# A change to a kernel

A Trainium2 kernel in raw Bass. Each change is traced through the code before it is run; then its result is given, and at the end why.

## The inputs

From the reference program:

~~~python
D_MODEL = 1024
BATCH = 1
SEQ = 1024
DEPTH = 1
CHUNK = 64
LEFT_CHUNKS = 8
BAND = LEFT_CHUNKS + 1
CONV_WIDTH = D_MODEL // 2
CONV_GROUP = 64
CONV_GROUPS = CONV_WIDTH // CONV_GROUP
CONV_K = 3
HEAD_DIM = 64
N_HEADS = (D_MODEL - CONV_WIDTH) // HEAD_DIM
ATTN_WIDTH = N_HEADS * HEAD_DIM
MIX_WIDTH = CONV_WIDTH + ATTN_WIDTH
IN_COLS = 3 * CONV_WIDTH + 3 * ATTN_WIDTH
REL_CLIP = 128
REL_TABLE = (CHUNK - 1) + REL_CLIP + 1
D_FF = 4 * D_MODEL
EPS = 1e-6
NEG_INF = -1e30
kernel_name = "hybrid_conv_chunkattn_block"
_drawn_inputs = setup_inputs
def setup_inputs(seed: int = 0) -> dict:
    key = jax.random.key(seed)
    ks = jax.random.split(key, 16)
    f32 = jnp.float32
    nrm = lambda k, shp, sc: jax.random.normal(k, shp, f32) * sc
    gain = lambda k, shp: 1.0 + 0.01 * jax.random.normal(k, shp, f32)
    return {
        "x": jax.random.normal(ks[0], (BATCH, SEQ, D_MODEL), f32),
        "norm_mix_g": gain(ks[1], (DEPTH, D_MODEL)),
        "w_in": nrm(ks[2], (DEPTH, D_MODEL, IN_COLS), D_MODEL ** -0.5),
        "conv_w": nrm(ks[3], (DEPTH, CONV_K, CONV_WIDTH), CONV_K ** -0.5),
        "conv_b": nrm(ks[4], (DEPTH, CONV_WIDTH), 0.01),
        "q_norm_g": gain(ks[5], (DEPTH, HEAD_DIM)),
        "k_norm_g": gain(ks[6], (DEPTH, HEAD_DIM)),
        "rel_bias": nrm(ks[7], (DEPTH, N_HEADS, REL_TABLE), 0.1),
        "conv_out_g": gain(ks[8], (DEPTH, CONV_WIDTH)),
        "attn_out_g": gain(ks[9], (DEPTH, ATTN_WIDTH)),
        "w_out": nrm(ks[10], (DEPTH, MIX_WIDTH, D_MODEL), MIX_WIDTH ** -0.5),
        "norm_mlp_g": gain(ks[11], (DEPTH, D_MODEL)),
        "w_mlp_in": nrm(ks[12], (DEPTH, D_MODEL, D_FF), D_MODEL ** -0.5),
        "w_mlp_out": nrm(ks[13], (DEPTH, D_FF, D_MODEL), D_FF ** -0.5),
    }
def setup_inputs(seed=0):
    import zlib
    import numpy as np
    out = dict(_drawn_inputs(seed))
    spreads = {}
    factors = {'norm_mix_g': 3.826,
     'conv_b': 64.0,
     'q_norm_g': 8.0,
     'k_norm_g': 8.0,
     'conv_out_g': 58.037,
     'attn_out_g': 56.689,
     'norm_mlp_g': 36.648,
     'rel_bias': 5.814}
    for name, (base, spread) in spreads.items():
        noise = np.random.default_rng([zlib.crc32(name.encode()), seed]).standard_normal(out[name].shape)
        drawn = base * np.exp(spread * noise) if base else spread * noise
        out[name] = __import__('jax').numpy.asarray(drawn.astype(out[name].dtype))
    for name, factor in factors.items():
        out[name] = (out[name] * factor).astype(out[name].dtype)
    return out
~~~

## The kernel

This version passes the check below. Parts that the changes do not touch are left out, as marked.

~~~python
import concourse.bass as bass
from concourse import mybir
from contextlib import ExitStack
F32 = mybir.dt.float32
F32R = mybir.dt.float32r
ALU = mybir.AluOpType
ACT = mybir.ActivationFunctionType
AX = mybir.AxisListType
P = 128
SEQ = 1024
DM = 1024
FF = 4 * DM
CHUNK = 64
LEFT = 8
CW = DM // 2
# ... lines 16 to 21 left out
NT = SEQ // P
KD = DM // P
HALF = 512
NH2 = SEQ // HALF
NPAIR = CW // P
PAIR = P // HD
MAXB = LEFT * CHUNK // P + 1
BANDW = MAXB * P
UNITS = NT * PAIR
# ... lines 31 to 35 left out
PASSES = ((0, 0), (0, 1), (1, 0))
HI, LO = 0, 1
CBASE = {"q": 3 * CW, "k": 4 * CW, "v": 5 * CW, "C": CW, "H": 2 * CW, "B": 0}
ORDER = ("q", "k", "v", "C", "H", "B")
NW = len(ORDER)
NSLOT = 3
def build(nc, x, norm_mix_g, w_in, conv_w, conv_b, q_norm_g, k_norm_g, rel_bias,
          conv_out_g, attn_out_g, w_out, norm_mlp_g, w_mlp_in, w_mlp_out, out):
    ctx = ExitStack()
    with ctx:
        BASE = 16512
        KB = 1024
        RA, RB, RC, RD, RE = (BASE + KB * o for o in (0, 64, 96, 128, 192))
        def plan(at):
            cur = [at]
# ... lines 51 to 58 left out
        actT = nc.alloc_sbuf_tensor_at("actT", [P, 2, KD, SEQ], F32R, offset=RA)
        xin = nc.alloc_sbuf_tensor_at("xin", [P, NT, DM], F32, offset=RB)
        ymix = nc.alloc_sbuf_tensor_at("ymix", [P, NT, KD, P], F32, offset=RB)
        put, top = plan(RB)
        w1 = put("w1", [P, 2, 2, KD, P], F32R)
# ... lines 64 to 78 left out
        wo = nc.alloc_sbuf_tensor_at("wo", [P, KD, 2, DM], F32R, offset=RD)
# ... lines 80 to 82 left out
        wsl = put("wsl", [P, NSLOT, 2, KD, P], F32R)
# ... lines 84 to 93 left out
        woraw = nc.alloc_sbuf_tensor_at("woraw", [P, 2 * KD, SEQ], F32, offset=RA)
# ... lines 95 to 98 left out
        raw = put("raw", [P, 2, KD * P], F32)
# ... lines 100 to 102 left out
        prm_all = put("prm_all", [P, 6, NPAIR], F32)
# ... lines 104 to 109 left out
        negm = put("negm", [P, UNITS], F32)
        esum = put("esum", [P, UNITS], F32)
# ... lines 112 to 116 left out
        def col(t):
            c = (t + NT // 2) % NT * P
            return slice(c, c + P)
        W0, W1_, W2_, CB, CG, AG = range(6)
        PJ = ctx.enter_context(nc.psum_tensor("PJ", [P, 2, HALF], F32))
        SC = ctx.enter_context(nc.psum_tensor("SC", [P, 2 * HALF], F32))
        PT = ctx.enter_context(nc.psum_tensor("PT", [P, 2 * HALF], F32))
        OB = ctx.enter_context(nc.psum_tensor("OB", [P, HALF], F32))
        SS = ctx.enter_context(nc.psum_tensor("SS", [P, HALF], F32))
        UP, UQ = OB[:, 0:2 * P].rearrange("p (b c) -> p b c", b=2), OB[:, 2 * P:4 * P]
        MM2BANK = [SC[:, 0:HALF], SC[:, HALF:2 * HALF], PT[:, 0:HALF], PT[:, HALF:2 * HALF], OB[:, :], SS[:, :]]
# ... lines 128 to 132 left out
        ssx_done sdx_done rsx_done xs_done tr_done xhi_done xlo_done junk_done
        whi_done w_ready proj_done ones_done vt_done sc_done pt_done pv_done us_done uq_done oq_done ot_done
# ... lines 135 to 137 left out
        wohi_done wo_ready ymhi_done ym_ready mix_done hadd_done
        mm1_done mm2_done relu_done hsq_done hhi_done hlo_done acc_done
        """.split()
        s = {n: ctx.enter_context(nc.semaphore(n)) for n in names}
        PRIMED = 3
# ... lines 143 to 147 left out
        wor_in = [ctx.enter_context(nc.semaphore(f"wor_in{i}")) for i in range(KD)]
# ... lines 149 to 154 left out
        N_B = NPAIR * NW
        RAW_B = N_B // 2
        G = 2 * NW
# ... lines 158 to 161 left out
        def _(sp):
            def load_in(it, w, more=0):
                cols = bass.ds(it * P + (CBASE[ORDER[w]] + more * P), P)
                sp.dma_start(raw_k[:, w % 2], w_in_t[:, :, cols]).then_inc(raw_in[w % 2], 16)
# ... lines 166 to 171 left out
            for i, g in enumerate((q_norm_g, k_norm_g)):
# ... lines 173 to 181 left out
            with sp.Fori(1, NPAIR) as nxt:
# ... lines 183 to 185 left out
            for w in range(2, NW):
                sp.wait_ge(s["w_ready"], (NPAIR - 1) * NW + w - 1)
                load_in(NPAIR - 1, w)
            sp.wait_ge(s["proj_done"], PRIMED + (NPAIR - 1) * G + 9)
            for k in range(KD):
# ... lines 191 to 218 left out
        def _(pool):
# ... lines 220 to 223 left out
            with pool.Fori(0, NPAIR) as it:
                for w in range(NW):
                    sl = w % NSLOT
                    pool.wait_ge(raw_in[w % 2], it * (NW // 2 * 16) + 16 * (w // 2 + 1))
                    wait_alone(pool, s["proj_done"], it * G + (PRIMED + (w + 1 if w >= NSLOT else w - 2)))
                    nc.gpsimd.tensor_copy(wsl[:, sl, HI], raw_k[:, w % 2]).then_inc(s["whi_done"], 1)
                    pool.wait_ge(s["whi_done"], it * NW + (w + 1))
                    nc.gpsimd.tensor_tensor(wsl[:, sl, LO], raw_k[:, w % 2], wsl[:, sl, HI].bitcast(F32),
                                            ALU.subtract).then_inc(s["w_ready"], 1)
            pool.wait_ge(s["tr_done"], NT + NT // 2)
            with pool.Fori(0, NFB) as b:
                for j, (kind, f) in enumerate(D_ORDER):
                    pool.wait_ge(raw_in[j % 2], b * (ND // 2 * 16) + 16 * (RAW_B + j // 2 + 1))
                    if kind == "w1":
                        wait_alone(pool, s["mm1_done"], b * (2 * FT) + (PRIMED + 2 * f - 2))
                        hi, lo, src = w1[:, f % 2, HI], w1[:, f % 2, LO], raw_k[:, j % 2]
                    else:
                        wait_alone(pool, s["mm2_done"], b * (2 * NT) + 1)
                        hi, lo, src = w2[:, HI, f], w2[:, LO, f], raw[:, j % 2, :]
                    nc.gpsimd.tensor_copy(hi, src).then_inc(s["whi_done"], 1)
                    pool.wait_ge(s["whi_done"], b * ND + (N_B + j + 1))
                    nc.gpsimd.tensor_tensor(lo, src, hi.bitcast(F32), ALU.subtract).then_inc(s["w_ready"], 1)
        GROUPS = (("q", 0), ("k", 0), ("v", 0), ("q", 1), ("k", 1), ("v", 1),
                  ("C", 0), ("H", 0), ("B", 0), ("C", 1), ("H", 1), ("B", 1))
        QKGROUP = (0, 1, 3, 4)
        TURN = (-1, 0, 2, 3, 4, 6)
        OTURN = (5, 9)
        LAST_OTURN = 7
# ... lines 252 to 258 stand in the diff
            return n % 2 if n < 4 else 2
        def keys(u):
            return min(u // 2 + 1, MAXB)
        def score_at(u):
            return P if keys(u) == MAXB else 0
        @block.scalar
        def _(act):
            act.sem_inc(s["ss_read"], 2)
            act.dma_start(rb[:, :], rel_bias[0]).then_inc(s["rel_in"], 16)
            act.wait_ge(s["masks_ok"], 3)
            act.activation(osd[:, 0:1], eps[:, 0:1], ACT.Sqrt).then_inc(s["act_warm"], 1)
            def x_stats(t):
                act.wait_ge(x_in[t], 16)
                if t:
                    act.wait_ge(s["ssx_done"], t)
                act.activation(junk[:, :], xin[:, t, :], ACT.Square, accum_out=ssx[:, t:t + 1]).then_inc(s["ssx_done"], 1)
# ... lines 275 to 277 left out
            def x_hi(t):
                act.wait_ge(s["tr_done"], t + 1)
                act.activation(actT[:, HI, :, t * P:(t + 1) * P],
                               (SC, PT)[t % 2][:, :].rearrange("p (k c) -> p k c", c=P), ACT.Copy).then_inc(s["xhi_done"], 1)
# ... lines 282 to 288 left out
            def take(it, n):
# ... lines 290 to 292 left out
                act.wait_ge(s["proj_done"], it * G + (PRIMED + g + 1))
                act.activation(zs[:, n % 2], PJ[:, g % 2], ACT.Copy).then_inc(s["zs_done"], 1)
                squares(it, n, PJ[:, g % 2])
            def deviation(it, n):
                act.wait_ge(s["ones_done"], it * 6 + (n + 1))
                act.activation(sq[:, zbuf(n)], SS[:, :], ACT.Sqrt, bias=eps[:, 0:1], scale=1.0 / HD).then_inc(s["ss_read"], 1)
            def qk_hi(it, n):
                act.wait_ge(s["zn_done"], it * 4 + (n + 1))
                act.activation((qT, kT)[n % 2][:, HI, half(n // 2)], zs[:, n % 2], ACT.Copy).then_inc(s["hi_done"], 1)
            def v_copy(it, n):
                g = 2 + 3 * n
                act.wait_ge(s["proj_done"], it * G + (PRIMED + g + 1))
                act.activation(vT[:, :], PJ[:, g % 2], ACT.Copy).then_inc(s["vcopy_done"], 1)
            def v_hi(it, n):
                act.wait_ge(s["vt_done"], it * 2 + (n + 1))
                act.activation(V[:, 4 * n:4 * n + 4, :, HI],
                               PT[:, HALF:SEQ].rearrange("p (t a d) -> p t a d", t=4, a=PAIR), ACT.Copy
                               ).then_inc(s["vhi_done"], 1)
            def c_copy(it, n):
                g = 6 + 3 * n
                act.wait_ge(s["proj_done"], it * G + (PRIMED + g + 1))
                if n:
                    act.wait_ge(s["u_done"], it * 2 + 1)
                act.activation(cs[:, :], PJ[:, g % 2], ACT.Copy).then_inc(s["cs_done"], 1)
            def exps(it, u):
                L = P * keys(u)
                act.wait_ge(s["sm_done"], it * UNITS + (u + 1))
                act.activation(prob[:, u % 2, 0:L], prob[:, u % 2, 0:L], ACT.Exp, bias=negm[:, u:u + 1], scale=-1.0,
                               accum_out=esum[:, u:u + 1]).then_inc(s["exp_done"], 1)
            def pt_hi(it, u):
                L = P * keys(u)
                act.wait_ge(s["pt_done"], it * UNITS + (u + 1))
                act.activation(pT[:, HI, 0:L], PT[:, 0:L], ACT.Copy).then_inc(s["pthi_done"], 1)
# ... lines 326 to 328 left out
            def o_store(it, g):
                act.wait_ge(s["ot_done"], it * 2 + (g + 1))
                act.activation(ymix[:, 4 * g:4 * g + 4, bass.ds(it + NPAIR, 1), :].rearrange("p t o c -> p t (o c)"),
                               SS[:, :].rearrange("p (t c) -> p t c", c=P), ACT.Copy,
# ... lines 333 to 343 left out
            def ym_hi(t):
                act.activation(actT[:, HI, :, col(t)], ymix[:, t], ACT.Copy).then_inc(s["ymhi_done"], 1)
            def wo_hi(k):
                act.wait_ge(wor_in[k], 16)
                act.activation(wo[:, k, HI, :].rearrange("p (a c) -> p a c", a=2), woraw[:, 2 * k:2 * k + 2, 0:HALF], ACT.Copy
                               ).then_inc(s["wohi_done"], 1)
            def iteration(it, last):
                exps(it, 0)
                for u in range(UNITS):
                    if u + 1 < UNITS:
# ... lines 354 to 357 left out
                    if u == 1:
                        deviation(it, 2)
# ... lines 360 to 362 left out
                        qk_hi(it, 2)
                        v_copy(it, 1)
                    if u == 4:
                        deviation(it, 3)
                        v_hi(it, 1)
                    if u == 5:
                        c_copy(it, 0)
                    if u == 6:
                        qk_hi(it, 3)
                    if u == 9:
                        act.wait_ge(s["y_done"], it * 2 + 1)
                        squares(it, 4, zs[:, 2])
                    if u == 10:
                        o_dev(it, 0)
                        c_copy(it, 1)
                    if u == 11:
# ... lines 379 to 391 stand in the diff
                    bias_load(it + 1)
                    qk_hi(it + 1, 0)
                    deviation(it + 1, 1)
                    o_dev(it, 1)
                    v_copy(it + 1, 0)
                    qk_hi(it + 1, 1)
# ... lines 398 to 409 stand in the diff
                    wo_hi(4)
                    o_store(it, 1)
                    act.wait_ge(s["znc_done"], 2 * NPAIR)
# ... lines 413 to 419 stand in the diff
            x_hi(NT - 2)
            x_hi(NT - 1)
            take(0, 1)
            deviation(0, 0)
            qk_hi(0, 0)
            deviation(0, 1)
            v_copy(0, 0)
            act.wait_ge(s["skew_out"], 16)
            bias_load(0)
            v_hi(0, 0)
            qk_hi(0, 1)
            with act.Fori(0, NPAIR - 1) as it:
                iteration(it, False)
            iteration(NPAIR - 1, True)
# ... lines 434 to 440 stand in the diff
                act.activation(ymix[:, t].rearrange("p k c -> p (k c)"), h[:, t, :], ACT.Square,
                               accum_out=ssx[:, t:t + 1]).then_inc(s["ssx_done"], 1)
                act.wait_ge(s["ssx_done"], NT + t + 1)
                act.activation(sdx[:, t:t + 1], ssx[:, t:t + 1], ACT.Sqrt, bias=eps[:, 0:1],
                               scale=1.0 / DM).then_inc(s["sdx_done"], 1)
                if t + 2 < NT:
                    ym_hi(t + 2)
                if t >= 1:
                    hn_hi(t - 1)
            hn_hi(NT - 1)
            with act.Fori(0, NFB) as b:
                def h_relu(g):
                    act.wait_ge(s["mm1_done"], b * (2 * FT) + (PRIMED + g + 1))
                    act.activation(relu[:, g % 2], PJ[:, g % 2], ACT.Relu).then_inc(s["relu_done"], 1)
                def h_hi(g):
                    act.wait_ge(s["hsq_done"], b * (2 * FT) + (g + 1))
                    act.activation(hid[:, HI, g // 2, half(1 - g % 2)], hsq[:, g % 2], ACT.Copy
# ... lines 458 to 462 left out
        def _(dve):
            vec = nc.vector
            vec.memset(eps[:, :], EPS).then_inc(s["masks_ok"], 1)
            vec.memset(bias[0:HD, :, BANDW - CHUNK:BANDW], NEG).then_inc(s["masks_ok"], 1)
            vec.memset(bias[HD:P, :, 0:CHUNK], NEG).then_inc(s["masks_ok"], 1)
            vec.memset(ones[:, :].bitcast(F32), 0.0).then_inc(s["mask_set"], 1)
            dve.wait_ge(s["mask_set"], 1)
            vec.memset(ones[0:HD, 0:HD].bitcast(F32), 1.0).then_inc(s["mask_set"], 1)
            vec.memset(ones[HD:P, HD:P].bitcast(F32), 1.0).then_inc(s["mask_set"], 1)
            flat = BANDW - CLIP
            dve.wait_ge(s["rel_in"], 16)
            vec.tensor_copy(rev[:, 0:flat], rb[:, NTAB - 1:NTAB].broadcast_to([NHEAD, flat])).then_inc(s["rev_built"], 1)
            vec.tensor_copy(rev[:, flat:flat + NTAB - 1], rb[:, NTAB - 2::-1]).then_inc(s["rev_built"], 1)
            vec.tensor_copy(rev[:, flat + NTAB - 1:REVW],
                            rb[:, 0:1].broadcast_to([NHEAD, REVW - flat - NTAB + 1])).then_inc(s["rev_built"], 1)
            def x_scale(t):
                dve.wait_ge(s["sdx_done"], t + 1)
                vec.reciprocal(rsx[:, t:t + 1], sdx[:, t:t + 1]).then_inc(s["rsx_done"], 1)
# ... lines 481 to 488 stand in the diff
                x_scale(t)
                if t >= 2:
                    dve.wait_ge(s["xhi_done"], t - 1)
                    lo_part(t - 2, slice((t - 2) * P, (t - 1) * P))
            def squares_lo(it, n):
                dve.wait_ge(s["sqh_done"], it * 6 + (n + 1))
                vec.tensor_tensor(sql[:, n % 2], sq[:, zbuf(n)], sqh[:, n % 2].bitcast(F32), ALU.subtract
                                  ).then_inc(s["sql_done"], 1)
            def inverse(it, n, part=None, extra=0):
                b = zbuf(n)
                c = slice(0, HALF) if part is None else slice(part * (HALF // 2), (part + 1) * (HALF // 2))
                if part != 1:
                    dve.wait_ge(s["ss_read"], it * 8 + (TURN[n] + 3 + extra))
                op = vec.reciprocal(sq[:, b, c], sq[:, b, c])
                if part != 0:
                    op.then_inc(s["rs_done" if n < 4 else "rsc_done"], 1)
# ... lines 505 to 508 left out
            def qk_lo(it, n):
                dst = (qT, kT)[n % 2]
                dve.wait_ge(s["hi_done"], it * 4 + (n + 1))
                vec.tensor_tensor(dst[:, LO, half(n // 2)], zs[:, n % 2], dst[:, HI, half(n // 2)].bitcast(F32),
                                  ALU.subtract).then_inc(s["qklo_done"], 1)
            def conv_gate(it, n):
                g = 7 + 3 * n
                dve.wait_ge(s["proj_done"], it * G + (PRIMED + g + 1))
                dve.wait_ge(s["cs_done"], it * 2 + (n + 1))
                dve.wait_ge(s["halo_done"], it * 2 + (n + 1))
                vec.tensor_tensor(ub[:, 2:HALF + 2], PJ[:, g % 2], cs[:, :], ALU.mult).then_inc(s["u_done"], 1)
            def conv_tap(it, n, i):
                z = zs[:, 2]
                if i == 0:
# ... lines 523 to 526 left out
                    vec.tensor_scalar(z, ub[:, 2:HALF + 2], prm[:, W2_:W2_ + 1], prm[:, CB:CB + 1], ALU.mult, ALU.add
                                      ).then_inc(s["t1_done"], 1)
                if i == 1:
                    dve.wait_ge(s["t1_done"], it * 2 + (n + 1))
                    vec.scalar_tensor_tensor(z, ub[:, 1:HALF + 1], prm[:, W1_:W1_ + 1], z, ALU.mult, ALU.add
                                             ).then_inc(s["t2_done"], 1)
                if i == 2:
                    dve.wait_ge(s["t2_done"], it * 2 + (n + 1))
                    vec.scalar_tensor_tensor(z, ub[:, 0:HALF], prm[:, W0:W0 + 1], z, ALU.mult, ALU.add
# ... lines 536 to 539 left out
            def conv_out(it, n):
                g = 8 + 3 * n
                dve.wait_ge(s["proj_done"], it * G + (PRIMED + g + 1))
                vec.tensor_tensor(zs[:, 2], PJ[:, g % 2], zs[:, 2], ALU.mult).then_inc(s["y_done"], 1)
            def conv_scale(it, n):
                dve.wait_ge(s["rsc_done"], it * 2 + (n + 1))
                vec.scalar_tensor_tensor(ymix[:, 4 * n:4 * n + 4, bass.ds(it, 1), :].rearrange("p t o c -> p t (o c)"),
                                         zs[:, 2].rearrange("p (t c) -> p t c", c=P), prm[:, CG:CG + 1],
                                         sq[:, 2].rearrange("p (t c) -> p t c", c=P), ALU.mult, ALU.mult
                                         ).then_inc(s["znc_done"], 1)
            def v_lo(it, n):
                dve.wait_ge(s["vhi_done"], it * 2 + (n + 1))
                t = slice(4 * n, 4 * n + 4)
                vec.tensor_tensor(V[:, t, :, LO], PT[:, HALF:SEQ].rearrange("p (t a d) -> p t a d", t=4, a=PAIR),
                                  V[:, t, :, HI].bitcast(F32), ALU.subtract).then_inc(s["vlo_done"], 1)
            def scores(it, u):
                L = P * keys(u)
                wait_alone(dve, s["sc_done"], it * UNITS + (u + 1))
                c0 = score_at(u)
                vec.tensor_tensor_reduce(out=prob[:, u % 2, 0:L], in0=SC[:, c0:c0 + L], in1=bias[:, u % 2, BANDW - L:BANDW],
                                         scale=-1.0, scalar=3.0e38, op0=ALU.add, op1=ALU.min,
                                         accum_out=negm[:, u:u + 1]).then_inc(s["sm_done"], 1)
            def pt_lo(it, u):
                L = P * keys(u)
                dve.wait_ge(s["pthi_done"], it * UNITS + (u + 1))
                vec.tensor_tensor(pT[:, LO, 0:L], PT[:, 0:L], pT[:, HI, 0:L].bitcast(F32), ALU.subtract
                                  ).then_inc(s["ptlo_done"], 1)
            def u_sum(it, u):
                dve.wait_ge(s["pv_done"], it * UNITS + (u + 1))
                if u >= 2:
                    dve.wait_ge(s["uq_done"], it * UNITS + (u - 1))
                vec.tensor_reduce(uT[:, u % 2], UP.rearrange("p b c -> p c b"), AX.X, ALU.add
                                  ).then_inc(s["us_done"], 1)
            og = on[:, :, :].rearrange("p g (u d) -> p g u d", d=HD)
            def o_sum(it, j):
                dve.wait_ge(s["uq_done"], it * UNITS + 2 * (j + 1))
                vec.tensor_reduce(og[:, j // 4, 2 * (j % 4):2 * (j % 4) + 2], UQ.rearrange("p (u a d) -> p u d a", u=2, a=2),
                                  AX.X, ALU.add).then_inc(s["oq_done"], 1)
            def per_unit(a):
                return a[:, :].rearrange("p (u o) -> p u o", o=1).broadcast_to([P, 8, HD])
            def o_scale(it, g):
                dve.wait_ge(s["exp_done"], it * UNITS + 8 * (g + 1))
                vec.reciprocal(orl[:, :], esum[:, 8 * g:8 * g + 8]).then_inc(s["rl_done"], 1)
                dve.wait_ge(s["rl_done"], it * 2 + (g + 1))
                dve.wait_ge(s["oq_done"], it * (UNITS // 2) + 4 * (g + 1))
                vec.tensor_tensor(og[:, g], og[:, g], per_unit(orl), ALU.mult).then_inc(s["osc_done"], 1)
                dve.wait_ge(s["osc_done"], it * 2 + (g + 1))
                vec.tensor_tensor(osq[:, :], on[:, g], on[:, g], ALU.mult).then_inc(s["osq_done"], 1)
                dve.wait_ge(s["osq_done"], it * 2 + (g + 1))
                vec.tensor_reduce(oss[:, :], osq[:, :].rearrange("p (u d) -> p u d", d=HD), AX.X, ALU.add
                                  ).then_inc(s["oss_done"], 1)
            def o_norm(it, g):
                dve.wait_ge(s["osd_done"], it * 2 + (g + 1))
                vec.reciprocal(ors[:, :], osd[:, :]).then_inc(s["ors_done"], 1)
                dve.wait_ge(s["ors_done"], it * 2 + (g + 1))
                vec.tensor_tensor(og[:, g], og[:, g], per_unit(ors), ALU.mult).then_inc(s["on_done"], 1)
            def ym_lo(t):
                dve.wait_ge(s["ymhi_done"], t + 1)
                vec.tensor_tensor(actT[:, LO, :, col(t)], ymix[:, t], actT[:, HI, :, col(t)].bitcast(F32), ALU.subtract
                                  ).then_inc(s["ym_ready"], 1)
            def wo_lo(k):
                dve.wait_ge(s["wohi_done"], k + 1)
                vec.tensor_tensor(wo[:, k, LO, :].rearrange("p (a c) -> p a c", a=2), woraw[:, 2 * k:2 * k + 2, 0:HALF],
# ... lines 603 to 609 stand in the diff
                    inverse(it, 2, 0)
                if at == "2a":
                    inverse(it, 2, 1)
                if at == "2b":
                    qk_scale(it, 2)
                    squares_lo(it, 3)
                if at == "3b":
                    qk_lo(it, 2)
                if at == "4b":
                    inverse(it, 3, 0)
                if at == "5a":
                    inverse(it, 3, 1)
                if at == "5b":
                    qk_scale(it, 3)
                    v_lo(it, 1)
                if at == "6b":
                    qk_lo(it, 3)
                if at == "7a":
                    conv_gate(it, 0)
                if at == "7b":
                    conv_tap(it, 0, 0)
                    conv_tap(it, 0, 1)
                if at == "8a":
                    conv_tap(it, 0, 2)
                if at == "9a":
                    conv_out(it, 0)
                if at == "9b":
                    o_scale(it, 0)
                if at == "10a":
                    squares_lo(it, 4)
                if at == "10b":
                    o_norm(it, 0)
                if at == "11b":
                    inverse(it, 4, 0)
                if at == "12a":
# ... lines 645 to 667 stand in the diff
                vec.memset(ub[:, 0:2], 0.0).then_inc(s["halo_done"], 1)
                dve.wait_ge(s["bias_in"], it * 64 + 64)
                scores(it, 0)
                for u in range(UNITS):
                    if u % 2 and u >= 3:
                        o_sum(it, (u - 3) // 2)
                    if u + 1 < UNITS:
                        scores(it, u + 1)
                    if u >= 1:
                        u_sum(it, u - 1)
                    extras(it, f"{u}a", last)
                    pt_lo(it, u)
                    extras(it, f"{u}b", last)
                if not last:
                    inverse(it + 1, 0, 0)
                    u_sum(it, UNITS - 1)
                    squares_lo(it + 1, 1)
                    inverse(it + 1, 0, 1)
                    qk_scale(it + 1, 0)
                    o_sum(it, UNITS // 2 - 1)
                    o_scale(it, 1)
                    inverse(it + 1, 1)
                    qk_scale(it + 1, 1)
                    qk_lo(it + 1, 0)
                    o_norm(it, 1)
                    qk_lo(it + 1, 1)
# ... lines 694 to 713 stand in the diff
                dve.wait_ge(s["xhi_done"], t + 1)
                lo_part(t, slice(t * P, (t + 1) * P))
# ... lines 716 to 723 stand in the diff
            qk_lo(0, 0)
            v_lo(0, 0)
            qk_lo(0, 1)
            with dve.Fori(0, NPAIR - 1) as it:
                iteration(it, False)
            iteration(NPAIR - 1, True)
            for t in range(NT):
                dve.wait_ge(xr_in[t], 16)
                for a in range(2):
                    if t == NT - 1 and a == 1:
# ... lines 734 to 740 stand in the diff
                    dve.wait_ge(s["g_again"], 16)
                dve.wait_ge(s["sdx_done"], NT + t + 1)
                vec.reciprocal(rsx[:, t:t + 1], sdx[:, t:t + 1]).then_inc(s["rsx_done"], 1)
                dve.wait_ge(s["rsx_done"], NT + t + 1)
                vec.scalar_tensor_tensor(ymix[:, t].rearrange("p k c -> p (k c)"), h[:, t, :], rsx[:, t:t + 1], gB[:, :],
# ... lines 746 to 754 stand in the diff
                    vec.scalar_tensor_tensor(hsq[:, g % 2], PJ[:, g % 2], 0.0, relu[:, g % 2], ALU.max, ALU.mult
                                             ).then_inc(s["hsq_done"], 1)
                def h_lo(g):
                    dve.wait_ge(s["hhi_done"], b * (2 * FT) + (g + 1))
                    c = half(1 - g % 2)
                    vec.tensor_tensor(hid[:, LO, g // 2, c], hsq[:, g % 2], hid[:, HI, g // 2, c].bitcast(F32),
                                      ALU.subtract).then_inc(s["hlo_done"], 1)
                for g in range(2 * FT):
                    h_square(g)
                    h_lo(g)
                for m in range(2 * NT):
                    t, a = m // 2, m % 2
                    dve.wait_ge(s["mm2_done"], b * (2 * NT) + (m + 2))
                    vec.tensor_tensor(h[:, t, half(a)], MM2BANK[2 * (t % 3) + a], h[:, t, half(a)], ALU.add
                                      ).then_inc(s["acc_done"], 1)
        @block.tensor
        def _(pe):
            mm = nc.tensor.matmul
            pe.sem_inc(s["proj_done"], PRIMED)
            pe.sem_inc(s["mm1_done"], PRIMED)
            pe.wait_ge(s["consts"], 2)
            def x_transpose(t):
# ... lines 777 to 779 left out
                bank = (SC, PT)[t % 2]
                for k in range(KD):
                    last = nc.tensor.transpose(bank[:, k * P:(k + 1) * P], xin[:, t, k * P:(k + 1) * P], ident[:, :])
                last.then_inc(s["tr_done"], 1)
            def group_product(it, g, r, first=False):
                kind, hf = GROUPS[g]
                w, k, (a, b) = ORDER.index(kind), r // 3, PASSES[r % 3]
                if r == 0:
                    if hf == 0:
# ... lines 789 to 798 left out
                last = mm(PJ[:, g % 2], wsl[:, w % NSLOT, a, k], actT[:, b, k, half(hf)],
                          start=(r == 0), stop=(r == 3 * KD - 1))
                if r == 3 * KD - 1:
                    last.then_inc(s["proj_done"], 1)
            def sum_squares(it, n, extra=0):
                pe.wait_ge(s["sql_done"], it * 6 + (n + 1))
                pe.wait_ge(s["ss_read"], it * 8 + (TURN[n] + 2 + extra))
                mm(SS[:, :], ones[:, :], sqh[:, n % 2], start=True, stop=False)
                mm(SS[:, :], ones[:, :], sql[:, n % 2], start=False, stop=True).then_inc(s["ones_done"], 1)
            def score(it, u):
# ... lines 809 to 813 left out
                if u:
                    pe.wait_ge(s["sm_done"], it * UNITS + u)
                at = score_at(u)
                k0 = (t - nb + 1) * P - at
                for c0, c1 in ((at, min(HALF, at + nb * P)), (HALF, at + nb * P)):
                    if c0 < c1:
                        for n, (a, b) in enumerate(PASSES):
                            last = mm(SC[:, c0:c1], qT[hp, a, t * P:(t + 1) * P], kT[hp, b, k0 + c0:k0 + c1],
                                      start=(n == 0), stop=(n == 2))
                last.then_inc(s["sc_done"], 1)
            def prob_transpose(it, u):
                pe.wait_ge(s["exp_done"], it * UNITS + (u + 1))
                if u == 8:
                    pe.wait_ge(s["vlo_done"], it * 2 + 2)
                if u:
                    pe.wait_ge(s["ptlo_done"], it * UNITS + u)
                for j in range(keys(u)):
                    last = nc.tensor.transpose(PT[:, j * P:(j + 1) * P], prob[:, u % 2, j * P:(j + 1) * P], ident[:, :])
                last.then_inc(s["pt_done"], 1)
            def prob_v(it, u):
                t, hh = u // 2, u % 2
                nb = keys(u)
                pe.wait_ge(s["ptlo_done"], it * UNITS + (u + 1))
                if u == 0:
                    pe.wait_ge(s["vlo_done"], it * 2 + 1)
                if u % 2 == 0 and u:
                    pe.wait_ge(s["oq_done"], it * (UNITS // 2) + u // 2)
                for j in range(nb):
                    last = mm(UP,
                              V[:, t - nb + 1 + j, hh].rearrange("p a d -> p (a d)"), pT[:, :, j * P:(j + 1) * P],
                              start=(j == 0), stop=(j == nb - 1))
                last.then_inc(s["pv_done"], 1)
            def u_transpose(it, u):
                pe.wait_ge(s["us_done"], it * UNITS + (u + 1))
                nc.tensor.transpose(UQ[:, u % 2 * P:(u % 2 + 1) * P], uT[:, u % 2], ident[:, :]).then_inc(s["uq_done"], 1)
            def o_transpose(it, g, turn):
                pe.wait_ge(s["on_done"], it * 2 + (g + 1))
                pe.wait_ge(s["ss_read"], it * 8 + (turn + 2))
# ... lines 852 to 857 stand in the diff
                    last = nc.tensor.transpose(PT[:, HALF + t * P:HALF + (t + 1) * P], vT[:, t * P:(t + 1) * P], ident[:, :])
                last.then_inc(s["vt_done"], 1)
            def iteration(it, last):
                n = 0
                def fill(count):
                    nonlocal n
                    for m in range(n, n + count):
                        g = NLEAD + m // (3 * KD)
                        group_product(it + g // G, g % G, m % (3 * KD))
                    n += count
                def extras(at):
                    if at == "1a":
                        sum_squares(it, 2)
                    if at == "4a":
                        sum_squares(it, 3)
                    if at == "4b":
                        v_transpose(it, 1)
                    if at == "10b":
# ... lines 876 to 885 stand in the diff
                    if u >= 2:
                        u_transpose(it, u - 2)
                    if u + 1 < UNITS:
                        score(it, u + 1)
                    fill(count // 2)
                    extras(f"{u}a")
                    if u >= 1:
                        prob_v(it, u - 1)
                    prob_transpose(it, u)
                    fill(count - count // 2)
                    extras(f"{u}b")
                if not last:
                    rest = REST + 4 * 3 * KD - n
                    fill(rest - 54)
                    u_transpose(it, UNITS - 2)
                    prob_v(it, UNITS - 1)
                    fill(6)
                    u_transpose(it, UNITS - 1)
                    fill(12)
                    sum_squares(it + 1, 1)
                    fill(18)
                    v_transpose(it + 1, 0)
                    fill(12)
                    o_transpose(it, 1, OTURN[1])
# ... lines 910 to 917 stand in the diff
            pe.wait_ge(s["xlo_done"], 4)
            for g in (0, 1):
                for r in range(3 * KD):
                    if r in (8, 16):
                        x_transpose(4 + 2 * g + r // 16)
                    group_product(0, g, r, first=True)
                if g:
                    sum_squares(0, 0, 1)
            for r in range(3 * KD):
                group_product(0, 2, r)
            sum_squares(0, 1, 1)
            pe.wait_ge(s["xlo_done"], NT)
            for r in range(3 * KD):
                group_product(0, 3, r)
                if r == 10:
                    v_transpose(0, 0)
# ... lines 934 to 968 stand in the diff
            with pe.Fori(0, NFB) as b:
                for g in range(2 * FT):
                    f = g // 2
                    if g % 2 == 0:
                        pe.wait_ge(s["w_ready"], b * ND + (N_B + D_ORDER.index(("w1", f)) + 1))
                    if g >= 2:
                        pe.wait_ge(s["hsq_done"], b * (2 * FT) + (g - 1))
                    for k in range(KD):
                        for n, (x0, x1) in enumerate(PASSES):
                            last = mm(PJ[:, g % 2], w1[:, f % 2, x0, k], actT[:, x1, k, half(1 - g % 2)],
                                      start=(k == 0 and n == 0), stop=(k == KD - 1 and n == 2))
                    last.then_inc(s["mm1_done"], 1)
                def mm2(t, a, f):
                    for n, (x0, x1) in enumerate(PASSES):
                        last = mm(MM2BANK[2 * (t % 3) + a], hid[:, x0, f, col(t)], w2[:, x1, f, half(a)],
                                  start=(f == 0 and n == 0), stop=(f == FT - 1 and n == 2))
                    if f == FT - 1:
                        last.then_inc(s["mm2_done"], 1)
# ... lines 987 to 1016 left out
~~~

## The check

Each version is built for the chip and then run in the instruction-level simulator with its race detector on. The run must end, and the outputs must be finite and agree with the reference within bounds. A version can fail by a data race, a semaphore race, a deadlock, NaN or inf, wrong values, a read of memory that it has not written, or a refusal by the build. The simulator fills memory that was never written with NaN and refuses most reads of bytes that still belong to an earlier tile.

## Change 1, to the kernel above

~~~diff
--- before.py
+++ after.py
@@ -252,7 +252,7 @@
         NLEAD = 4
         REST = (G - NLEAD) * 3 * KD
         FILL = (15,) * 12 + (12,) * 4
-        FILL_LAST = (13,) * 14 + (10, 0)
+        FILL_LAST = (14,) * 13 + (10, 0, 0)
         def half(n):
             return slice(n * HALF, (n + 1) * HALF)
         def zbuf(n):
@@ -379,13 +379,17 @@
                         deviation(it, 4)
                     if u == 12:
                         o_store(it, 0)
-                    if u == (14 if last else 13):
+                    if u == 13:
                         act.wait_ge(s["y_done"], it * 2 + 2)
                         squares(it, 5, zs[:, 2])
                     if u == 14 and not last:
                         take(it + 1, 0)
-                    if u == 15 and not last:
+                    if u == 15:
                         deviation(it, 5)
+                    if u == 14 and last:
+                        act.wait_ge(s["proj_done"], PRIMED + NPAIR * G)
+                        ym_hi(0)
+                        wo_hi(0)
                 if not last:
                     deviation(it + 1, 0)
                     take(it + 1, 1)
@@ -398,12 +402,9 @@
                     v_hi(it + 1, 0)
                     o_store(it, 1)
                 else:
-                    act.wait_ge(s["proj_done"], PRIMED + NPAIR * G)
-                    ym_hi(0)
-                    wo_hi(0)
                     wo_hi(1)
+                    ym_hi(1)
                     wo_hi(2)
-                    deviation(it, 5)
                     act.wait_ge(s["pv_done"], NPAIR * UNITS)
                     wo_hi(3)
                     o_dev(it, 1)
@@ -413,7 +414,6 @@
                     act.activation(osd[:, 0:1], eps[:, 0:1], ACT.Copy).then_inc(s["mix_done"], 1)
                     for k in range(5, KD):
                         wo_hi(k)
-                    ym_hi(1)
             act.wait_ge(s["rev_out"], 16)
             act.dma_start(skewd, bass.AP(revd.tensor, VARY, [[REVW, NHEAD], [0, P], [1, SKEW]])).then_inc(s["skew_out"], 16)
             take(0, 0)
@@ -434,7 +434,7 @@
             def hn_hi(t):
                 act.wait_ge(s["tr_done"], NT + t + 1)
                 act.activation(actT[:, HI, :, col(t)],
-                               (SC, PT)[t % 2][:, :].rearrange("p (k c) -> p k c", c=P), ACT.Copy).then_inc(s["xhi_done"], 1)
+                               (PT, SC)[t % 2][:, :].rearrange("p (k c) -> p k c", c=P), ACT.Copy).then_inc(s["xhi_done"], 1)
             for t in range(NT):
                 act.wait_ge(s["hadd_done"], 2 * t + 2)
                 act.wait_ge(s["ym_ready"], t + 1)
@@ -481,8 +481,8 @@
                 dve.wait_ge(s["rsx_done"], t + 1)
                 vec.scalar_tensor_tensor(xin[:, t, :], xin[:, t, :], rsx[:, t:t + 1], gB[:, :],
                                          ALU.mult, ALU.mult).then_inc(s["xs_done"], 1)
-            def lo_part(t, cols):
-                vec.tensor_tensor(actT[:, LO, :, cols], (SC, PT)[t % 2][:, :].rearrange("p (k c) -> p k c", c=P),
+            def lo_part(t, cols, banks=(SC, PT)):
+                vec.tensor_tensor(actT[:, LO, :, cols], banks[t % 2][:, :].rearrange("p (k c) -> p k c", c=P),
                                   actT[:, HI, :, cols].bitcast(F32), ALU.subtract).then_inc(s["xlo_done"], 1)
             dve.wait_ge(s["g_in"], 16)
             for t in range(NT):
@@ -603,7 +603,6 @@
                                   wo[:, k, HI, :].rearrange("p (a c) -> p a c", a=2).bitcast(F32), ALU.subtract
                                   ).then_inc(s["wo_ready"], 1)
             def extras(it, at, last):
-                gate1, tap1, tap23, out1, lo5 = ("12b", "13a", "13b", "14b", "15a") if last else ("11b", "12b", "13a", "13b", "14a")
                 if at == "0b":
                     squares_lo(it, 2)
                 if at == "1b":
@@ -645,23 +644,27 @@
                     inverse(it, 4, 1)
                 if at == "12b":
                     conv_scale(it, 0)
-                if at == gate1:
+                if at == "11b":
                     conv_gate(it, 1)
-                if at == tap1:
+                if at == "12b":
                     conv_tap(it, 1, 0)
-                if at == tap23:
+                if at == "13a":
                     conv_tap(it, 1, 1)
                     conv_tap(it, 1, 2)
-                if at == out1:
+                if at == "13b":
                     conv_out(it, 1)
-                if at == lo5:
+                if at == "14a":
                     squares_lo(it, 5)
-                if not last:
-                    if at == "15a":
+                if at == "14b" and last:
+                    ym_lo(0)
+                if at == "15a":
+                    if last:
+                        wo_lo(0)
+                    else:
                         squares_lo(it + 1, 0)
-                    if at == "15b":
-                        inverse(it, 5)
-                        conv_scale(it, 1)
+                if at == "15b":
+                    inverse(it, 5)
+                    conv_scale(it, 1)
             def iteration(it, last):
                 dve.wait_ge(s["ss_read"], it * 8 + 4)
                 vec.tensor_copy(prm[:, :], prm_all[:, :, bass.ds(it, 1)].rearrange("p a o -> p (a o)")).then_inc(s["prm_ready"], 1)
@@ -694,20 +697,15 @@
                     v_lo(it + 1, 0)
                 else:
                     u_sum(it, UNITS - 1)
-                    ym_lo(0)
-                    wo_lo(0)
                     wo_lo(1)
+                    ym_lo(1)
                     wo_lo(2)
                     o_sum(it, UNITS // 2 - 1)
                     o_scale(it, 1)
                     wo_lo(3)
                     o_norm(it, 1)
-                    wo_lo(4)
-                    inverse(it, 5)
-                    conv_scale(it, 1)
-                    for k in range(5, KD):
+                    for k in range(4, KD):
                         wo_lo(k)
-                    ym_lo(1)
             dve.wait_ge(s["masks_ok"], 3)
             squares_lo(0, 0)
             for t in (NT - 2, NT - 1):
@@ -716,8 +714,8 @@
             dve.wait_ge(s["prm_in"], 16 * 10)
             vec.tensor_scalar(gqk[:, 0:1], gqk[:, 0:1], HD ** -0.5, None, ALU.mult).then_inc(s["prm_g"], 1)
             dve.wait_ge(s["prm_g"], 1)
+            squares_lo(0, 1)
             inverse(0, 0, extra=1)
-            squares_lo(0, 1)
             qk_scale(0, 0)
             inverse(0, 1, extra=1)
             qk_scale(0, 1)
@@ -734,7 +732,7 @@
                         dve.wait_ge(s["mm2_done"], 1)
                     else:
                         dve.wait_ge(s["proj_done"], PRIMED + G * NPAIR + 2 * t + a + 1)
-                    vec.tensor_tensor(h[:, t, half(a)], PJ[:, a], h[:, t, half(a)], ALU.add).then_inc(s["hadd_done"], 1)
+                    vec.tensor_tensor(h[:, t, half(a)], SC[:, half(a)] if t == 1 else PJ[:, a], h[:, t, half(a)], ALU.add).then_inc(s["hadd_done"], 1)
                 if t + 2 < NT:
                     ym_lo(t + 2)
                 if t == 0:
@@ -746,9 +744,9 @@
                                          ALU.mult, ALU.mult).then_inc(s["xs_done"], 1)
                 if t >= 1:
                     dve.wait_ge(s["xhi_done"], NT + t)
-                    lo_part(t - 1, col(t - 1))
+                    lo_part(t - 1, col(t - 1), (PT, SC))
             dve.wait_ge(s["xhi_done"], 2 * NT)
-            lo_part(NT - 1, col(NT - 1))
+            lo_part(NT - 1, col(NT - 1), (PT, SC))
             with dve.Fori(0, NFB) as b:
                 def h_square(g):
                     dve.wait_ge(s["relu_done"], b * (2 * FT) + (g + 1))
@@ -852,6 +850,20 @@
                 for t in range(4):
                     last = nc.tensor.transpose(SS[:, t * P:(t + 1) * P], on[:, g, t * P:(t + 1) * P], ident[:, :])
                 last.then_inc(s["ot_done"], 1)
+            def w_out_products(t, hf, k):
+                for n, (a, b) in enumerate(PASSES):
+                    last = mm(SC[:, half(hf)] if t == 1 else PJ[:, hf], actT[:, a, k, col(t)], wo[:, k, b, half(hf)],
+                              start=(k == 0 and n == 0), stop=(k == KD - 1 and n == 2))
+                if k == KD - 1:
+                    last.then_inc(s["mm2_done" if t == NT - 1 and hf else "proj_done"], 1)
+            def w_out_both(k):
+                for t in range(2):
+                    if k == 0:
+                        pe.wait_ge(s["ym_ready"], t + 1)
+                    if t == 0:
+                        pe.wait_ge(s["wo_ready"], k + 1)
+                    for hf in range(2):
+                        w_out_products(t, hf, k)
             def v_transpose(it, n):
                 pe.wait_ge(s["vcopy_done"], it * 2 + (n + 1))
                 for t in range(4):
@@ -876,10 +888,10 @@
                         sum_squares(it, 4)
                     if at == "11b":
                         o_transpose(it, 0, OTURN[0])
-                    if at == "14b" and not last:
+                    if at == "14b":
                         sum_squares(it, 5)
-                    if at == "15b":
-                        sum_squares(*((it, 5) if last else (it + 1, 0)))
+                    if at == "15b" and not last:
+                        sum_squares(it + 1, 0)
                 score(it, 0)
                 for u in range(UNITS):
                     count = (FILL_LAST if last else FILL)[u]
@@ -910,8 +922,15 @@
                     fill(6)
                 else:
                     assert n == REST
+                    w_out_both(0)
                     u_transpose(it, UNITS - 2)
                     prob_v(it, UNITS - 1)
+                    w_out_both(1)
+                    u_transpose(it, UNITS - 1)
+                    for k in range(2, KD):
+                        w_out_both(k)
+                        if k == 5:
+                            o_transpose(it, 1, LAST_OTURN)
             for t in range(4):
                 x_transpose(t)
             pe.wait_ge(s["mask_set"], 3)
@@ -934,35 +953,22 @@
             with pe.Fori(0, NPAIR - 1) as it:
                 iteration(it, False)
             iteration(NPAIR - 1, True)
-            def w_out_products(t, hf, k):
-                for n, (a, b) in enumerate(PASSES):
-                    last = mm(PJ[:, hf], actT[:, a, k, col(t)], wo[:, k, b, half(hf)],
-                              start=(k == 0 and n == 0), stop=(k == KD - 1 and n == 2))
-                if k == KD - 1:
-                    last.then_inc(s["mm2_done" if t == NT - 1 and hf else "proj_done"], 1)
             def h_transpose(t):
                 pe.wait_ge(s["xs_done"], NT + t + 1)
                 if t >= 2:
                     pe.wait_ge(s["xlo_done"], NT + t - 1)
-                bank = (SC, PT)[t % 2]
+                bank = (PT, SC)[t % 2]
                 for k in range(KD):
                     last = nc.tensor.transpose(bank[:, k * P:(k + 1) * P], ymix[:, t, k, :], ident[:, :])
                 last.then_inc(s["tr_done"], 1)
-            pe.wait_ge(s["ym_ready"], 1)
-            for k in range(KD):
-                pe.wait_ge(s["wo_ready"], k + 1)
-                for hf in range(2):
-                    w_out_products(0, hf, k)
-                if k == 0:
-                    u_transpose(NPAIR - 1, UNITS - 1)
-                if k == 3:
-                    o_transpose(NPAIR - 1, 1, LAST_OTURN)
-            for t in range(1, NT):
+            for t in range(2, NT):
                 pe.wait_ge(s["ym_ready"], t + 1)
                 for hf in range(2):
-                    pe.wait_ge(s["hadd_done"], 2 * t - 1 + hf)
+                    pe.wait_ge(s["hadd_done"], 2 * t - 1 + hf if t > 2 else 1 + hf)
                     for k in range(KD):
                         w_out_products(t, hf, k)
+                if t == 2:
+                    h_transpose(0)
                 h_transpose(t - 1)
             h_transpose(NT - 1)
             pe.wait_ge(s["xlo_done"], 2 * NT)
~~~

### Trace

1. The hunks, in order.
- `FILL_LAST` becomes `(14,) * 13 + (10, 0, 0)`. It paces the PE projection products of the last pair into `PJ`.
- ACT, last pair: `squares(it, 5)` moves to u = 13 and `deviation(it, 5)` to u = 15. The `proj_done` wait, `ym_hi(0)` and `wo_hi(0)` move to u = 14 (`actT`, `wo`, `ymhi_done`, `wohi_done`).
- ACT tail: `wo_hi(1)`, `ym_hi(1)`, `wo_hi(2)`. The old `deviation(it, 5)` and the old final `ym_hi(1)` are gone.
- `hn_hi`, `lo_part` and `h_transpose` swap banks to `(PT, SC)` in the final phase.
- DVE `extras`: the last pair takes the ordinary places. `ym_lo(0)` goes to 14b, `wo_lo(0)` to 15a, and `inverse(it, 5)` with `conv_scale(it, 1)` to 15b.
- DVE tail: `u_sum(15)`, `wo_lo(1)`, `ym_lo(1)`, `wo_lo(2)`, and so on.
- DVE prologue: `squares_lo(0, 1)` now stands before `inverse(0, 0)`.
- The residual add reads `SC` when t == 1.
- PE: `w_out_both(k)` computes t = 0 (`PJ`) and t = 1 (`SC`). `sum_squares(it, 5)` moves to 14b.
- PE tail: `w_out_both(0)`, `u_transpose(14)`, `prob_v(15)`, `w_out_both(1)`, `u_transpose(15)`, then k = 2..7 with `o_transpose` after k = 5. The later loop starts at t = 2 with changed `hadd_done` waits.

2. Fill count. There are 13 + 3 = 16 entries and 14·13 + 10 = 192. `REST = (12 - 4) * 3 * 8` is 192, so `assert n == REST` holds and every u has an entry.

3. Do the gates still follow the groups in the last pair? Group g finishes at m = 24·(g − 3).
- Group 7 ends at 96. The running count is 84 after u = 5, 91 in 6a and 98 in 6b, before DVE 7a.
- Group 8 ends at 120. The count is 119 in 8a and 126 in 8b, before DVE `conv_out` at 9a.
- Group 10 ends at 168, which is 14·12, so it ends exactly at 11b. `conv_gate(it, 1)` at DVE 11b needs just that, and PE reaches it without DVE 11b.
- Group 11 ends at 192 in 13b (182 + 5 + 5), in time for `conv_out(it, 1)` at 13b.

No cycle is formed by these.

4. The SS bank turns. `TURN[5]` is 6, so `sum_squares(it, 5)` waits for `ss_read` at it·8 + 8. The preceding user is o_transpose 0 with turn 5, read by `o_store(it, 0)` at ACT u = 12. PE reaches the sum at 14b with `sql_done` it·6 + 6 coming from DVE 14a. ACT `deviation(it, 5)` at u = 15 waits for `ones_done` it·6 + 6. DVE `inverse(it, 5)` at 15b waits for it·8 + 9. Then `o_transpose(it, 1, 7)` waits for it·8 + 9 also. This chain is ordered the way the ordinary iterations order theirs, and the values agree.

5. Can ACT at u = 14 overwrite operands still in use? `ym_hi(0)` writes `actT` columns `col(0)` = 512..639 and stands behind `act.wait_ge(s["proj_done"], PRIMED + NPAIR * G)`, the last projection group, finished at PE 13b. It reads `ymix[:, 0]`: attention columns come from ACT's own `o_store(it, 0)` at u = 12. Convolution columns come from DVE `conv_scale(it, 0)` at 12b, ahead of the `conv_out(it, 1)` whose `y_done` ACT awaited at u = 13; the Trainium skill describes the VectorE queue as strict FIFO. `wo_hi(0)` has the same `proj_done` wait plus `wor_in[0]`. What else lies under `wo` is in omitted lines. DVE `ym_lo(0)` at 14b therefore gets `ymhi_done` = 1 and raises `ym_ready` to 1; `wo_lo(0)` at 15a raises `wo_ready` to 1.

6. PE after the unit loop. The loop issued `prob_v(it, u - 1)` for u up to 15, so the last one issued is `prob_v(it, 14)`, and `pv_done` stands at most at it·16 + 15. Next comes `w_out_both(0)`:
- t = 0: `pe.wait_ge(s["ym_ready"], 1)` and `pe.wait_ge(s["wo_ready"], 1)`. Both are met by step 5. The products go to `PJ[:, 0]` and `PJ[:, 1]`, whose last readers `conv_gate(it, 1)` and `conv_out(it, 1)` precede `ym_lo(0)` on DVE.
- t = 1: since k == 0, `pe.wait_ge(s["ym_ready"], 2)`.

Only `ym_lo` is shown to raise `ym_ready`, one per call, and the waits of the form `t + 1` leave no priming. The second increment must be `ym_lo(1)`.

7. Can `ym_lo(1)` be reached by then? DVE leaves its loop after `u_sum(it, 14)` (the u = 15 trip), `pt_lo(15)` and 15b. Its `else` branch begins:
   - `u_sum(it, UNITS - 1)`
   - `wo_lo(1)`
   - `ym_lo(1)`

   `u_sum(it, 15)` begins with `dve.wait_ge(s["pv_done"], it * UNITS + (u + 1))`, that is it·16 + 16. That value needs `prob_v(it, 15)`. In PE's `else` branch the order is `w_out_both(0)`, `u_transpose(it, UNITS - 2)`, `prob_v(it, UNITS - 1)`. PE is therefore held at `ym_ready` ≥ 2 before `prob_v(15)`, and DVE is held at `pv_done` ≥ it·16 + 16 before `ym_lo(1)`.

8. Is there a way out of that cycle? One candidate is that PE passes its wait and issues later matmuls. The Trainium skill's TensorE page allows only LDWEIGHTS to be pulled ahead of in-flight matmuls; matmuls stay in program order, and `prob_v(15)` is behind the wait in the stream. Another is that ACT supplies the missing count. ACT gives `ymhi_done` = 2 through `ym_hi(1)`, but does not raise `ym_ready`. It then stops at `act.wait_ge(s["pv_done"], NPAIR * UNITS)`, the same missing increment. In the version before the change, PE's first `ym_ready` wait came after `prob_v(it, UNITS - 1)`, and only for the value 1, so no such ring existed. The cycle has no timing in it.

9. Remaining places, briefly.
- Prologue: `squares_lo(0, 1)` needs `sqh_done` from `take(0, 1)`, which ACT issues before `deviation(0, 0)`; it does not wait for the inverse in any printed line. It uses `sql[:, 1]`, apart from slot 0.
- The SC products for t = 1 would begin after `score(15)` was read. `scores(15)` precedes `ym_lo(0)` on DVE, so the bank is free.
- The residual add order gives t = 2 the waits `hadd_done` 1 and 2, which match the `PJ` reads of t = 0.
- `h_transpose(0)` goes to `PT`, and `h_transpose(1)` to `SC`. PE has no `hadd_done` wait of its own before it, but `xs_done` NT + 2 comes from DVE after both t = 1 adds have read `SC`.
- Bank swaps agree in `hn_hi`, `lo_part` and `h_transpose`.

None of these final-phase places is reached in the last pair's blocked state.

10. Weighing. No race, unwritten read or illegal operand appears in the printed lines up to the start of the last pair's tail. The certain fault is the ring PE `ym_ready` ≥ 2 → DVE `ym_lo(1)` behind `u_sum(15)` → `pv_done` from PE `prob_v(15)`, which stands behind the first wait. It is met on every schedule, with ACT joining it at its own `pv_done` wait. The forecast is that the run stops in the last pair's tail with the engines waiting on each other.

Verdict before the run: it deadlocks (chance of passing: 3 in 100).

### Result

The version deadlocked.

~~~text
DeadlockException: Deadlock detected!
simulate(): machine quiescent with 40 timeline(s) still parked — deadlock:
  core 0 I-1800: parked on SemWait { wait: SyncWait { sync_type: semaphore, id: 132, ant_name: Some("pv_done"), wait_mode: sem_ge_imm, wait_value: Some(64), wait_reg: None }, receive_overhead_ns: 11 }
  core 0 I-202: parked on SemWait { wait: SyncWait { sync_type: semaphore, id: 174, ant_name: Some("mix_done"), wait_mode: sem_ge_imm, wait_value: Some(1), wait_reg: None }, receive_overhead_ns: 0 }
  core 0 I-3535: parked on SemWait { wait: SyncWait { sync_type: semaphore, id: 173, ant_name: Some("ym_ready"), wait_mode: sem_ge_imm, wait_value: Some(2), wait_reg: None }, receive_overhead_ns: 29 }
~~~

## Trying a fix

Steps 7 and 8 found it: `pv_done` 64 is `prob_v(3, 15)`, `ym_ready` 2 is `ym_lo(1)`; moving `ym_lo(1)` before `u_sum` cuts the ring. A second ring waits: `o_store(it, 1)` precedes `wo_hi(5)`, yet `o_transpose` follows `w_out_both(5)`. It must follow k = 4.

~~~diff
--- before.py
+++ after.py
@@ -697,7 +697,7 @@
                     v_lo(it + 1, 0)
                 else:
+                    ym_lo(1)
                     u_sum(it, UNITS - 1)
                     wo_lo(1)
-                    ym_lo(1)
                     wo_lo(2)
                     o_sum(it, UNITS // 2 - 1)
@@ -930,5 +930,5 @@
                     for k in range(2, KD):
                         w_out_both(k)
-                        if k == 5:
+                        if k == 4:
                             o_transpose(it, 1, LAST_OTURN)
             for t in range(4):
~~~

`ym_lo(1)` needs only `ymhi_done` 2, which ACT gives before its `pv_done` wait, so PE passes `w_out_both(0)` and reaches `prob_v(15)`. With k = 4, `o_transpose` needs only `wo_hi(4)`, which stands before `o_store`. Counts and bank owners stay the same. The residual phase traces cleanly in its printed lines. What remains is a race or an overlap in left-out allocations and DMA waits, uncovered once the rings are gone. Chance of passing: 86 in 100.

The patched version passed the check.

The pass confirms that both moves together leave no ring; neither was run alone, nor was either run on a chip. The patch cures the fault. It puts `ym_lo(1)` ahead of `u_sum` and `o_transpose` one k earlier. "It must follow k = 4" is too strong: k = 3 also breaks the ring. "Needs only `wo_hi(4)`" omits the waits for `on_done` and `ss_read`. Issuing `u_transpose(it, UNITS - 2)` and `prob_v(it, UNITS - 1)` before `w_out_both(0)` would mend the first ring too (not run).

## Why change 1 failed

The deciding rule comes from the code: no engine may wait for an increment that depends on its own later instruction. The run stopped in the first ring; the second breaks the same rule. Before the change, `o_transpose` stood after k = 3, so the product before it needed no `wo_hi` beyond 3, and ACT could reach `o_store(it, 1)`. The Trainium skill's TensorE page keeps matmuls in program order, so a chip would hang on the failing version too (not run).

The trace in hindsight. Steps 6 and 7 decided it, with the real ring. Step 9 is false in "PE has no `hadd_done` wait of its own before it": at t = 2 PE waits for `hadd_done` 1 and 2 before `h_transpose(1)`. They cover only the t = 0 reads; `xs_done` NT + 2 covers the `SC` reads.

The trace missed the second ring, at k = 5, which the tries found from the code before any message could show it. Step 9's prologue check rests partly on the left-out body of `squares`, and step 5 left what lies under `wo` open. The patched version keeps both orders and passed.

To carry over. When output products are hoisted into an attention tail, follow each new PE wait to its producer's queue and check that nothing ahead of that producer needs a later PE instruction. After finding one ring, repeat this for every k up to a moved transpose.
